# A change to a kernel

A Trainium2 kernel in Tile. Each change is traced through the code before it is run; then its result is given, and at the end why.

## The inputs

From the reference program:

~~~python
D_MODEL = 1024
BATCH = 1
SEQ = 1024
DEPTH = 2
CTX_LEN = 256
GRID_W = 64
BLOCK = 128
WINDOW = 128
ROPE_BASE = 10000.0
NORM_EPS = 1e-6
NEG_INF = -1e30
F32 = jnp.float32
MIX_W = D_MODEL
RW_HEAD = 64
RW_W = MIX_W // 4
RW_HEADS = RW_W // RW_HEAD
RW_DECAY_LORA = 32
RW_ICLR_LORA = 32
RW_GATE_LORA = 64
RW_GN_EPS = 64e-5
DF_W = MIX_W // 4
DF_HEADS = 4
DF_V = DF_W // DF_HEADS
DF_QK = DF_V // 2
GQ_W = MIX_W - RW_W - DF_W
GQ_HEAD = 64
GQ_HEADS = GQ_W // GQ_HEAD
GQ_KV = 2
GQ_GROUP = GQ_HEADS // GQ_KV
D_FF = ((8 * D_MODEL // 3 + 127) // 128) * 128
IN_SIZES = (RW_W, RW_W, RW_W, RW_GATE_LORA, 2 * RW_DECAY_LORA, 2 * RW_ICLR_LORA,
            DF_HEADS * 2 * DF_QK, DF_HEADS * 2 * DF_QK, DF_W,
            GQ_HEADS * GQ_HEAD, GQ_KV * GQ_HEAD, GQ_KV * GQ_HEAD)
IN_W = sum(IN_SIZES)
kernel_name = 'hybrid_rwkv7_diffattn_swa_prefix_dit'
_first_inputs = setup_inputs
_narrow_inputs = setup_inputs
~~~

The reference program's inputs, by name, type and shape:

~~~text
x: float32 [1, 1024, 1024]
c: float32 [1, 1024]
ctx: float32 [1, 256, 1024]
c_ctx: float32 [1024]
ada_w: float32 [2, 1024, 6144]
ada_b: float32 [2, 6144]
norm_g: float32 [2, 4, 1024]
w_in: float32 [2, 1024, 2496]
w_out: float32 [2, 1024, 1024]
rw_conv: float32 [2, 3, 768]
rw_w0: float32 [2, 2, 256]
rw_w_up: float32 [2, 2, 32, 256]
rw_a0: float32 [2, 2, 256]
rw_a_up: float32 [2, 2, 32, 256]
rw_g_up: float32 [2, 64, 256]
rw_k_k: float32 [2, 256]
rw_k_a: float32 [2, 256]
rw_r_k: float32 [2, 4, 64]
rw_ln_g: float32 [2, 256]
rw_ln_b: float32 [2, 256]
df_lambda: float32 [2, 4, 32]
df_norm_g: float32 [2, 64]
gq_sink: float32 [2, 8]
ff_w_gate: float32 [2, 1024, 2816]
ff_w_up: float32 [2, 1024, 2816]
ff_w_down: float32 [2, 2816, 1024]
ff_conv_w: float32 [2, 3, 2816]
ff_conv_b: float32 [2, 2816]
~~~

## The kernel

This version passes the check below. Parts that the changes do not touch are left out, as marked.

~~~python
# ... lines 1 to 3 stand in the diff
import concourse.bass as bass
import concourse.tile as tile
from concourse import mybir
from concourse._compat import with_exitstack
F32 = mybir.dt.float32
F32R = mybir.dt.float32r
BF16 = mybir.dt.bfloat16
I32 = mybir.dt.int32
AF = mybir.ActivationFunctionType
# ... lines 13 to 16 left out
D = 1024
T = 1280
NT = 10
NCTX = 2
KD = 8
DFF = 2816
NF = DFF // 128
NEPS = 1e-6
# ... lines 25 to 28 left out
DEPTH = 2
# ... lines 30 to 52 left out
OPX = (1, 3, 5, 7)
# ... lines 54 to 58 left out
BASE = ("hA0", "fB", "x", "xj", "h")
DLD = (1, 1)
OPB = 1, 3, 3
ED = "p"
EX = "v"
EY = "v"
EZ = "p"
ES = "p"
EM = "v"
E1 = "p"
E2 = "v"
E3 = "p"
E4 = "v"
# ... lines 72 to 74 left out
ODB = 1
XB = 2
# ... lines 77 to 79 left out
ADB = 0
# ... lines 81 to 91 left out
UB = 2
# ... lines 93 to 113 left out
    same = (t[:, None] // 64) == (t[None, :] // 64)
# ... lines 115 to 147 left out
class K:
# ... lines 149 to 153 left out
        self.dp = ec(tc.tile_pool(name="dram", bufs=1, space=DRAM))
        self.sp = ec(tc.tile_pool(name="small", bufs=1))
        self.uid = 0
        self.rs = None
# ... lines 158 to 161 left out
    def sbuf(self, name, tags=(), side="left"):
        es = ExitStack()
        p = es.enter_context(self.tc.tile_pool(name=name, bufs=1, reuse_waits="tile", side=side))
        for t in tags:
            self.pools[t] = p
            es.callback(self.pools.pop, t)
        if not tags:
            self.mp = p
        return es
    def psum(self, name, banks, side="left"):
        es = ExitStack()
        self.pp = p = es.enter_context(self.tc.tile_pool(name=name, bufs=1, space=PSUM, reuse_waits="tile", side=side))
        for n, (t, k) in banks.items():
            self.banks[n] = (p, t, k)
            es.callback(self.banks.pop, n, None)
        return es
    def al(self, tag, shape, bufs=1, dt=F32, n=None):
        return self.pools.get(tag, self.mp).tile(shape, dt, tag=tag, bufs=bufs, name=self.nm(n or tag))
    def sm(self, shape, tag, bufs=2, dt=F32):
        return self.sp.tile(shape, dt, tag=tag, bufs=bufs, name=self.nm(tag))
    def bk(self, n):
        pool, tag, bufs = self.banks[n if n in self.banks else None]
        return pool.tile([128, 512], F32, tag=tag, bufs=bufs, name=self.nm(n))
    def dram(self, shape, n):
        return self.dp.tile(shape, F32, name=n, tag=n)
    def load(self, out, in_, q=None):
        (q or self.nc.sync).dma_start(out=out, in_=in_)
    def rsqrt(self, y, ss, scale, eps, n, op1=ALU.add, tag="n"):
        v = self.nc.vector
        p = ss.shape[0]
        h = self.sm([128, 8], (tag if tag in "do" else "n") + "h", RB)[:p, :n]
        it = self.sm([128, 8], (tag if tag in "do" else "n") + "i", RB, I32)[:p, :n]
        t = self.sm([128, 8], (tag if tag in "do" else "n") + "t", RB)[:p, :n]
        v.tensor_scalar(out=t, in0=ss, scalar1=scale, scalar2=eps, op0=ALU.mult, op1=op1)
        v.tensor_scalar(out=it, in0=t.bitcast(I32), scalar1=1, scalar2=None, op0=ALU.arith_shift_right)
        v.tensor_scalar(out=y.bitcast(I32), in0=it, scalar1=-1.0, scalar2=float(0x5F3759DF), op0=ALU.mult, op1=ALU.add)
        v.tensor_scalar(out=h, in0=t, scalar1=-0.5, scalar2=None, op0=ALU.mult)
        for _ in range(3):
            if tag in RSP:
                v = self.nc.gpsimd
            v.tensor_tensor(out=t, in0=y, in1=y, op=ALU.mult)
            v.tensor_tensor(out=t, in0=t, in1=h, op=ALU.mult)
            if tag in RSP:
                v.tensor_scalar(out=t, in0=t, scalar1=1.5, scalar2=None, op0=ALU.add)
                v.tensor_tensor(out=y, in0=t, in1=y, op=ALU.mult)
            else:
                v.scalar_tensor_tensor(out=y, in0=t, scalar=1.5, in1=y, op0=ALU.add, op1=ALU.mult)
    def split(self, hi, lo, src, eh, el):
        nc = self.nc
        if eh == "a":
            nc.scalar.activation(hi, src, AF.Copy)
        elif eh == "v":
            nc.vector.tensor_copy(hi, src)
        else:
            nc.gpsimd.tensor_copy(hi, src)
        e = nc.vector if el == "v" else nc.gpsimd
        e.tensor_tensor(out=lo, in0=src, in1=hi, op=ALU.subtract)
    def mm3(self, out, lh, ll, rh, rl, first, last):
        mm = self.nc.tensor.matmul
        mm(out, lh, rh, start=first, stop=False)
        mm(out, lh, rl, start=False, stop=False)
        mm(out, ll, rh, start=False, stop=last)
# ... lines 224 to 227 left out
        self.scr_mod = [self.dram([2, 6144], f"scr_mod{l}") for l in range(DEPTH)]
# ... lines 229 to 243 left out
        nc.scalar.activation(t, r, AF.Tanh, scale=0.5)
        nc.vector.tensor_scalar(out=t, in0=t, scalar1=1.0, scalar2=0.5, op0=ALU.add, op1=ALU.mult)
        nc.vector.tensor_tensor(out=t, in0=t, in1=r, op=ALU.mult)
        ps = self.bk("c")
# ... lines 248 to 280 left out
        rows = self.al("xj", [128, 128], 1, n="brow")[:24]
        self.load(rows[0:16], a["ada_b"][0, 0:2048].rearrange("(r p) -> r p", p=128))
        self.load(rows[16:24], a["norm_g"][0, 0].rearrange("(r p) -> r p", p=128))
        pt = self.bk("modT")
# ... lines 285 to 287 left out
        pt = self.bk("modT")
# ... lines 289 to 304 left out
        A = self.sm([128, 2, 8], "modA", 2)
# ... lines 306 to 315 left out
        ps = self.bk("modT")
# ... lines 317 to 319 left out
        A = self.sm([128, 2, 8], "modA", 2)
# ... lines 321 to 335 left out
        ps = self.bk("par")
        nc.tensor.transpose(ps[:, :116], r, self.ident[:116, :116])
        self.pt = self.sm([128, 116], "pt", 1)
# ... lines 339 to 399 left out
    def xsrc(self, i, t):
        if i < 0:
            if t < NCTX:
                return self.a["ctx"][0, t * 128:(t + 1) * 128, :]
            return self.a["x"][0, (t - NCTX) * 128:(t - NCTX + 1) * 128, :]
        return self.scr_x[i][t * 128:(t + 1) * 128, :]
# ... lines 406 to 411 left out
        rs = self.sm([128, 4], "nrs", 2)
        xs = []
# ... lines 414 to 427 left out
    def norm_steps(self, src, tiles, A, SH, dst, one=None, hb=HB):
# ... lines 429 to 431 left out
        xs = self.norm_rows(src, tiles)
# ... lines 433 to 443 left out
    GROUPS = (((2, 3, 4), (0, 1)), ((5, 6, 7), (8, 9)))
# ... lines 445 to 449 left out
        tiles = self.GROUPS[g][half]
# ... lines 451 to 499 left out
        ps = self.bk("tm")
# ... lines 501 to 509 left out
        t1 = self.al("ra", [128, 512], 2)
# ... lines 511 to 520 left out
    def parts(self, x, src, n, w, d, scale=1.0):
# ... lines 522 to 545 left out
        last = l == DEPTH - 1
        late = []
        for base, cols in self.ATTN:
# ... lines 549 to 600 left out
        last = l == DEPTH - 1
        hv = (0,) if last and g == 0 else (1, 0)
        W = self.wchunk(l, [(512, 448)])
# ... lines 604 to 606 left out
        W = self.wchunk(l, [(0, 512)])
# ... lines 608 to 615 left out
        pair = []
# ... lines 617 to 627 left out
        A, SH = self.mod
# ... lines 629 to 637 left out
        for _ in self.attn_proj(l, 0, self.W0, done):
# ... lines 639 to 649 left out
        raw = self.al("raw" + x, [128, 3, 258], 1)
# ... lines 651 to 658 left out
        res = []
# ... lines 660 to 672 left out
        return dict(v=[self.al("rv", [128, T], 2) for _ in range(2)], pq=two(), kb=two(), R=None,
                    G=[None] * 20, wa={},
                    wc=self.sm([128, 20, 2, 2], "wc", 1),
                    bon=[self.sm([128, 20], "bonus", 2) for _ in range(2)])
    def rw_prep(self, st, ct, pr, last, x=""):
        nc = self.nc
        v, wc = st["v"][ct], st["wc"]
        vv, gp, act, mm = nc.vector, nc.gpsimd, nc.scalar, nc.tensor.matmul
        pt, ph = self.pt, self.ph
# ... lines 682 to 694 left out
        act.activation(sq, k, AF.Square, scale=kkw)
# ... lines 696 to 698 left out
        rs = self.sm([128, 4], "kkrs", 2)
# ... lines 700 to 704 left out
        vv.tensor_tensor(out=th, in0=pw.rearrange("p (i d c) -> p i d c", i=2, d=2),
                         in1=w0c.unsqueeze(1).broadcast_to([128, 2, 2, 128]), op=ALU.add)
        act.activation(th, th, AF.Tanh, scale=0.5)
        yield
        thh = tmp([128, 2, 2, 128], "thh", F32R)
        act.activation(thh, th, AF.Copy, bias=1.0)
        thl = tmp([128, 2, 2, 128], "thl", F32R)
        vv.scalar_tensor_tensor(out=thl, in0=th, scalar=1.0, in1=thh, op0=ALU.add, op1=ALU.subtract)
        rx = tm1([128, 4, 64], "rx")
        act.activation(rx, rs.unsqueeze(2).broadcast_to([128, 4, 64]), AF.Copy)
        ps = self.bk("kk")
# ... lines 716 to 718 left out
        vv.scalar_tensor_tensor(out=kk, in0=k, scalar=kkw, in1=ps[:, :256], op0=ALU.mult, op1=ALU.mult)
# ... lines 720 to 729 left out
        act.activation(kd, ta, AF.Identity, scale=ph[:, 4 + ct:5 + ct], bias=ph[:, 6 + ct:7 + ct])
        vv.tensor_tensor(out=kd, in0=kd, in1=kb2, op=ALU.mult)
        vv.scalar_tensor_tensor(out=ta, in0=ta, scalar=1.0, in1=kk.unsqueeze(1).broadcast_to([128, 2, 256]),
                                op0=ALU.add, op1=ALU.mult)
# ... lines 734 to 767 left out
        gp.tensor_tensor(out=bs, in0=kd[:, 0], in1=kd[:, 1], op=ALU.add)
        vv.scalar_tensor_tensor(out=bs, in0=bs, scalar=rkw, in1=r, op0=ALU.mult, op1=ALU.mult)
# ... lines 770 to 797 left out
        vv = nc.vector if INV[self.l][b] == "v" else nc.gpsimd
# ... lines 799 to 821 left out
        mm, vv = nc.tensor.matmul, nc.vector
# ... lines 823 to 825 left out
        pair = [self.bk("gram") for _ in range(2)]
# ... lines 827 to 833 left out
        for h, ps in enumerate(pair):
# ... lines 835 to 840 left out
        ps = self.bk("off")
# ... lines 842 to 876 left out
        mm, vv, act = nc.tensor.matmul, nc.vector, nc.scalar
# ... lines 878 to 894 left out
        ys = self.al("ys", [128, 512], 2)
# ... lines 896 to 942 left out
    def rw_readout(self, st, tiles, tag="rt", bufs=6, end=False):
        nc = self.nc
        vv, gp, act, mm = nc.vector, nc.vector if end else nc.gpsimd, nc.scalar, nc.tensor.matmul
# ... lines 946 to 953 left out
        gp.tensor_tensor(out=xm, in0=xm, in1=x1, op=ALU.add)
        x8 = xm.rearrange("p t (a v) -> p (t a) v", v=64)
        bc = lambda ap, n: ap.unsqueeze(2).broadcast_to([128, n, 64])
        vv.tensor_reduce(out=m, in_=x8, axis=AX.X, op=ALU.add)
        vv.tensor_scalar(out=m, in0=m, scalar1=1.0 / 64, scalar2=None, op0=ALU.mult)
        gp.tensor_tensor(out=x8, in0=x8, in1=bc(m, 8), op=ALU.subtract)
        sq = tmp([128, 8, 64], "gsq")
        act.activation(sq, x8, AF.Square)
        vs, rs = self.al("rvs", [128, 8], 2), self.al("rrs", [128, 8], 2)
        vv.tensor_reduce(out=vs, in_=sq, axis=AX.X, op=ALU.add)
        self.rsqrt(rs, vs, 1.0 / 64, GEPS, 8, tag="g")
        yield
        gp.tensor_tensor(out=x8, in0=x8, in1=bc(rs, 8), op=ALU.mult)
# ... lines 967 to 977 left out
        gp.tensor_tensor(out=x8, in0=x8, in1=bv.rearrange("p t a v -> p (t a) v"), op=ALU.add)
# ... lines 979 to 982 left out
        vv.tensor_tensor(out=xm, in0=pg.rearrange("p (t c) -> p t c", t=2), in1=xm, op=ALU.mult)
# ... lines 984 to 993 left out
    def together(*gs):
        gs = list(gs)
        while gs:
            for g in list(gs):
                if next(g, gs) is gs:
                    gs.remove(g)
# ... lines 1000 to 1014 left out
        st = self.st = self.rw_begin()
# ... lines 1016 to 1023 left out
        st = self.st
# ... lines 1025 to 1055 left out
        tg(read((2, 9), end=True))
# ... lines 1057 to 1069 left out
        ps = self.bk(bank)
# ... lines 1071 to 1078 left out
        ps = self.bk(bank)
# ... lines 1080 to 1132 left out
        for _ in range(3):
# ... lines 1134 to 1138 left out
        vv, act, gp, mm = nc.vector, nc.scalar, nc.gpsimd, nc.tensor.matmul
        last = l == DEPTH - 1
# ... lines 1141 to 1258 left out
    def gq_units(self, l, late):
        nc = self.nc
        vv, act, gp, mm = nc.vector, nc.scalar, nc.gpsimd, nc.tensor.matmul
        t1 = 2 if l == DEPTH - 1 else 0
        units = []
        H = [{}, {}]
        for qt, g in ((qt, g) for qt in range(t1, NT) for g in range(2)):
            hs = H[g]
            def head(g=g, hs=hs):
# ... lines 1268 to 1276 left out
                raw = self.al("hA0", [128, NT, 64], 8, n="gvr")
                self.load(raw, self.scr_v[4 + g].rearrange("(t p) d -> p t d", p=128))
                v = [self.al(t, [128, n, 129], b, F32R, "gv") for t, n, b in (("hA0", 5, 8), ("fB", 4, 8), ("gv", 1, 2))]
                for x, r in zip(v, (raw[:, 0:5], raw[:, 5:9], raw[:, 9:10])):
                    gp.memset(x[:, :, 64:65].bitcast(F32), 1.0)
                    self.split(x[:, :, 0:64], x[:, :, 65:129], r, "v", "p")
                hs["v"] = [x[:, i] for x in v for i in range(x.shape[1])]
            us = {}
            kts = [0, 1] + (list(range(max(qt - 1, 2), min(qt + 1, NT - 1) + 1)) if qt >= NCTX else [])
            def scores(g=g, qt=qt, kts=kts, us=us, hs=hs, head=head):
# ... lines 1287 to 1293 stand in the diff
                    self.cast(self.band3, self.a["k_band"])
                src = self.scr_gq[qt, :, 4 * g:4 * g + 4]
                self.cast(q1.rearrange("p (h t) -> p h t", h=4), src)
                self.cast(q2[0:64].rearrange("p (h t) -> p h t", h=4), src[0:64])
                nloc = len(kts) - 2
                m2 = self.al("gmx", [128, 2, 4], 2)
                def prod(o, h, k0, n):
                    hc = slice(h * 128, h * 128 + 128)
# ... lines 1302 to 1366 left out
    def post(self, y, ss, rs, gate, x, out, junk):
        nc = self.nc
        for h in range(2):
            j = self.al(junk, [128, 512], UB if junk == "fu" else 1, BF16)
            nc.scalar.activation(j, y[h], AF.Square, accum_out=ss[:, h:h + 1])
        nc.vector.tensor_tensor(out=ss[:, 2:3], in0=ss[:, 0:1], in1=ss[:, 1:2], op=ALU.add)
        self.rsqrt(rs, ss[:, 2:3], 1.0 / D, NEPS, 1, tag="o")
        for h in range(2):
            c = slice(h * 512, h * 512 + 512)
            t = self.al("cv", [128, 512], 2, n="po")
            nc.vector.scalar_tensor_tensor(out=t, in0=y[h], scalar=rs, in1=gate[:, c], op0=ALU.mult, op1=ALU.mult)
# ... lines 1378 to 1385 stand in the diff
            rt, rb = dict(wl=("wraw", 3), wraw=("xj", 1)).get(t, ("wr", 2))
            r = self.al(rt, [128, 512], rb, n="wr")
            self.load(r, self.a["w_out"][l, k * 128:(k + 1) * 128, h * 512:h * 512 + 512])
            if t == "fraw":
                hi, lo = (self.al(t, [128, 512], 2, F32R, n) for n in ("oh", "ol"))
            else:
                w = self.al(t, [128, 2, 512], bufs[t], F32R, "ow")
# ... lines 1393 to 1396 left out
    def outproj(self, l, src, dst, A2):
        nc = self.nc
        last = l == DEPTH - 1
        W, done = self.W, 0
        blk, todo = self.ffn_first(dst, *A2)
        rest = todo[-1][1]
        self.rs, sums = self.sm([128, NT], "rows", 2), self.sm([128, 2, NT], "rsum", 1)
        def rows(t0, t1):
# ... lines 1405 to 1415 stand in the diff
                    k = 4 * b + i
                    nc.tensor.transpose(ps[:, i * 128:i * 128 + 128], y[:, k * 128:k * 128 + 128], self.ident)
                p3 = ps.rearrange("p (k t) -> p k t", k=4)
                nc.scalar.activation(yh[:, 4 * b:4 * b + 4], p3, AF.Copy)
                nc.vector.tensor_tensor(out=yl[:, 4 * b:4 * b + 4], in0=p3, in1=yh[:, 4 * b:4 * b + 4], op=ALU.subtract)
            return x, yh, yl
        tiles = list(range(NCTX if last else 0, NT))
        nxt = head(tiles[0])
        for t in tiles:
            x, yh, yl = nxt
# ... lines 1426 to 1439 stand in the diff
                for h in range(2):
                    nc.scalar.activation(self.al(junk, [128, 512], UB if junk == "fu" else 1, BF16), x[:, h * 512:h * 512 + 512], AF.Square, accum_out=sums[:, h, t:t + 1])
            ready = [p for p in todo if p[1] <= done]
            if ready:
# ... lines 1444 to 1452 stand in the diff
        def finish():
            end()
            rows(rest, NT)
        return blk, finish
    FFN = (
        ((322, (((0, 1), ((0, 1, 0, 256),)), ((2, 3, 4), ((0, 258, 0, 64), (1, 0, 64, 320)))),
# ... lines 1459 to 1468 stand in the diff
        return {b: [self.al(t, [128, 2, n], 8, F32R, "h" + b) for _ in range(4)]
                for b, t in (("11", "hA0"), ("21", "hA0"), ("22", "fB"), ("T3", "fB"))}
    def ffn_first(self, src, A, SH):
        n, subs, zeros, halo, nb = self.FFN[self.l][0]
        blk = self.ffn_blocks(0)
        for half, z in zeros:
            for b in ("22", "T3") if half else ("11", "21"):
# ... lines 1476 to 1482 stand in the diff
        for t in tiles:
            x = (self.al("x", [128, D], self.xb) if slots is None else self.al(slots, [128, D], 3, n="x"))[:r]
            self.load(x, self.xsrc(src, t)[:r])
            self.nc.vector.tensor_scalar(out=x, in0=x, scalar1=self.rs[:r, t:t + 1], scalar2=None, op0=ALU.mult)
            xs.append(x)
        return xs
    def ffn_part(self, src, tiles, segs, A, SH, blk):
# ... lines 1490 to 1492 left out
        xs = self.ffn_rows(src, tiles, r)
        for kk in range(4):
            low = {}
            for b, k in enumerate((kk, kk + 4)):
                ps = self.bk("hTp")
                for i, x in enumerate(xs):
                    nc.tensor.transpose(ps[:, i * 128:i * 128 + r], x[:, k * 128:k * 128 + 128], self.ident[:r, :r])
# ... lines 1500 to 1506 stand in the diff
                        self.split(o[:, 0, c0:c0 + w], o[:, 1, c0:c0 + w], h, "v", "p")
                    if half == 0:
                        put("21" if b else "11")
                    elif b == 0:
                        low[c0] = h
                    else:
                        put("22")
                        nc.gpsimd.tensor_tensor(out=h, in0=h, in1=low[c0], op=ALU.subtract)
                        put("T3")
            yield
    def ffn_second(self, src, A, SH):
        nc = self.nc
        vv, gp = nc.vector, nc.gpsimd
        n, subs, zeros, halo, _ = self.FFN[self.l][1]
        xs = [self.ffn_rows(src, ts, slots="wraw" if i else None) for i, (ts, _) in enumerate(subs)]
# ... lines 1522 to 1526 left out
        blk = self.ffn_blocks(1)
        for b in ("T1", "T2", "T4"):
            blk[b] = []
        for x, (ts, segs) in zip(xs, subs):
            for kk in range(4):
                for b, k in enumerate((kk, kk + 4)):
# ... lines 1533 to 1535 left out
                    for half, c0, t0, w in segs:
                        nc.scalar.activation(raws[kk][:, half, b, c0:c0 + w], ps[:, t0:t0 + w], AF.Identity,
                                             scale=A[:, 0, k:k + 1], bias=SH[:, 0, k:k + 1])
        for kk, r in enumerate(raws):
# ... lines 1540 to 1554 left out
            for b, x in (("T1", t14[:, :, 0]), ("T2", t2), ("T4", t14[:, :, 1])):
                blk[b].append(x)
        return blk
    def ffn_T(self, blk):
        vv, gp = self.nc.vector, self.nc.gpsimd
        n = self.FFN[self.l][0][0]
        for b in ("T1", "T2", "T4"):
            blk[b] = []
        for kk in range(4):
            b11, b21, b22, t3 = (blk[b][kk] for b in ("11", "21", "22", "T3"))
            s = self.al("fraw", [128, 2, n], 2, n="ts")
            vv.tensor_tensor(out=s, in0=t3, in1=b11, op=ALU.add)
# ... lines 1567 to 1573 stand in the diff
            gp.tensor_tensor(out=r[:, 1], in0=r[:, 1], in1=b21[:, 1], op=ALU.subtract)
            t = self.al("T14", [128, 2, 2, n], 4, F32R)
            self.split(t[:, 0], t[:, 1], r, "a", "v")
            for b, x in (("T1", t[:, :, 0]), ("T2", t2), ("T4", t[:, :, 1])):
                blk[b].append(x)
    PROD = dict(P1=("11", "11"), P2=("12", "21"), P3=("S4", "22"), P4=("22", "T4"), P5=("S1", "T1"), P6=("S2", "T2"), P7=("S3", "T3"))
# ... lines 1580 to 1585 stand in the diff
        last = l == DEPTH - 1
        nm = self.nm
        ft = lambda sh, tag, bufs, dt=F32: self.al(tag, sh, bufs, dt)
        fb = lambda n: self.bk(n)
        lay = self.FFN[l]
        n = lay[0][0]
        W = 2 * n
        m = slice(1, W - 1)
        eng = lambda e: vv if e == "v" else gp
        self.ffn_T(nxt)
        before()
        nrs = None if last else self.sm([128, NT], "rows", 2)
        for g in range(2):
            blk = nxt
            tiles = [(t, p[0][0] * n + p[0][1] + 128 * j) for ts, p in lay[g][1] for j, t in enumerate(ts)]
            ys = []
# ... lines 1602 to 1688 stand in the diff
                t = ft([128, W], "cv", 2)
                gp.tensor_scalar(out=t[:, m], in0=raw[:, m], scalar1=w3[1], scalar2=bb, op0=ALU.mult, op1=ALU.add)
                vv.scalar_tensor_tensor(out=t[:, m], in0=raw[:, 0:W - 2], scalar=w3[0], in1=t[:, m], op0=ALU.mult, op1=ALU.add)
                vv.scalar_tensor_tensor(out=t[:, m], in0=raw[:, 2:W], scalar=w3[2], in1=t[:, m], op0=ALU.mult, op1=ALU.add)
                act.activation(t[:, m], t[:, m], AF.Silu)
                eng(EM).tensor_tensor(out=t[:, m], in0=q[:, m], in1=t[:, m], op=ALU.mult)
                g2 = ft([128, 2, W], "ahl", 3, F32R)
# ... lines 1696 to 1706 left out
            def down(f0, fin=iter(()), side=iter(())):
                for i, (t, c) in enumerate(tiles):
                    for h in range(2):
# ... lines 1710 to 1712 left out
                        hs = slice(h * 512, h * 512 + 512)
# ... lines 1714 to 1798 left out
    def run(self):
        for l in range(DEPTH):
# ... lines 1801 to 1804 left out
            if l == 0:
                base = self.sbuf("base0", BASE)
                in_a = self.sbuf("ina0", ("aw", "ab", "am"))
# ... lines 1808 to 1814 left out
            in_a = self.sbuf(f"inc{l}", ("stg",))
# ... lines 1816 to 1823 left out
            df_p = self.psum(f"pd{l}", {**{n: ("x", XB) for n in (("ds", "op") if ADB else ("ds", "ada", "op"))}, **{n: ("o", ODB) for n in (("od", "yTo", "o") if ODB + XB > 3 else ("od", "yTo"))}}, "right")
# ... lines 1825 to 1833 left out
            ada = self.ada(1, range(8, 24), 4) if last else K.chain(self.ada(0, range(8, 24), 4), self.ada(1, range(8), 4))
            late = []
            units = self.df_units(l, late)
            with self.tc.high_priority(HPO[l]) if HPO[l] else ExitStack():
                K.blend((self.streams(units, late, LEAD[l], AHD[l]), sum(u[2] + u[3] for u in units)),
                        (ada, ADS[l] * (16 if last else 24)))
            for es in (p_m, p_r, mx_b, mx_a, df_s):
# ... lines 1841 to 1850 stand in the diff
            late = []
# ... lines 1852 to 1864 stand in the diff
            ff_t = self.sbuf(f"fft{l}", ("T2", "T14"), "right")
            with self.psum(f"pf{l}", {"m": ("m", 4), "hTp": ("m", 4)}, "right"):
# ... lines 1867 to 1874 stand in the diff
CONSTS = ["k_ident", "k_gmask", "k_tri", "k_cols", "k_band", "k_mask8", "k_rope_df", "k_rope_gq"]
@with_exitstack
def kernel_body(ctx: ExitStack, tc: tile.TileContext, *args):
    names = ARGS + CONSTS
    K(ctx, tc, dict(zip(names, args)), args[-1]).run()
def kernel(**inputs):
    import concourse.bacc as _bacc
    import concourse.tile as _tile
# ... lines 1883 to 1887 left out
    for name in ARGS + CONSTS:
        arr = np.ascontiguousarray(np.asarray(inputs[name] if name in ARGS else hc[name]))
        arrays[f"in_{name}_dram"] = arr
        args.append(nc.dram_tensor(f"in_{name}_dram", arr.shape, _mybir.dt.from_np(arr.dtype), kind="ExternalInput").ap())
    args.append(nc.dram_tensor("out_0_dram", (1, 1024, 1024), F32, kind="ExternalOutput").ap())
# ... lines 1893 to 1896 left out
~~~

## The check

Each version is built for the chip and then run in the instruction-level simulator with its race detector on. The run must end, and the outputs must be finite and agree with the reference within bounds. A version can fail by a data race, a semaphore race, a deadlock, NaN or inf, wrong values, a read of memory that it has not written, or a refusal by the build. The simulator fills memory that was never written with NaN and refuses most reads of bytes that still belong to an earlier tile. Tile gives a tile its slot at its first write; tiles of one tag take their slots in the order in which the code first writes them, while other ready work may be reordered; a deadlock over slots is found when the kernel is built.

## Change 1, to the kernel above

~~~diff
--- before.py
+++ after.py
@@ -1,3 +1,4 @@
+import itertools
 import math
 from contextlib import ExitStack
 import numpy as np
@@ -1287,7 +1288,7 @@
                 if qt == t1:
                     head()
                 KH, KL = hs["K"]
-                q = self.al("x", [128, 2, 512], 3, F32R, "gq")
+                q = self.al(*(("x" if qt % 2 else "fraw", [128, 2, 512], 2) if l == DEPTH - 1 else ("x", [128, 2, 512], 3)), F32R, "gq")
                 q1, q2 = us["q1"], us["q2"] = q[:, 0], q[:, 1]
                 if qt >= NCTX and self.band3 is None:
                     self.band3 = self.al("band3", [128, 384], 1, F32R)
@@ -1378,8 +1379,11 @@
             nc.gpsimd.tensor_tensor(out=x[:, c], in0=x[:, c], in1=t, op=ALU.add)
         self.load(out, x)
     def op_weights(self, l):
-        slots = ["fwh"] * 3 + ["fraw"] + ["dh"] * 2 + ["dl"] * 2 + ["yacc"] * 5 + ["wl"] * 2 + ["wraw"]
-        bufs = dict(fwh=3, fraw=2, wraw=3, dh=2, dl=2, yacc=5, wl=3)
+        if l == DEPTH - 1:
+            slots = ["wo"] * 8 + ["fwh"] * 3 + ["wo"] + ["wl"] * 3 + ["wraw"]
+        else:
+            slots = ["fwh"] * 3 + ["fraw"] + ["dh"] * 2 + ["dl"] * 2 + ["yacc"] * 5 + ["wl"] * 2 + ["wraw"]
+        bufs = dict(fwh=3, fraw=2, wraw=3, dh=2, dl=2, yacc=5, wl=3, wo=9)
         self.W = [[], []]
         for i, t in enumerate(slots):
             h, k = divmod(i, KD)
@@ -1405,11 +1409,11 @@
             nc.vector.tensor_tensor(out=sums[:, 0, t0:t1], in0=sums[:, 0, t0:t1], in1=sums[:, 1, t0:t1], op=ALU.add)
             self.rsqrt(self.rs[:, t0:t1], sums[:, 0, t0:t1], 1.0 / D, NEPS, t1 - t0)
         def head(t):
-            y = self.al("y", [128, D], OPB[1])
+            y = self.al("fraw", [128, D], 2, n="y") if last else self.al("y", [128, D], OPB[1])
             self.load(y, self.scr_y[t * 128:t * 128 + 128, :])
-            x = self.al("ahl", [128, D], 3, n="xr")
+            x = self.al("ahl", [128, D], 2 if last else 3, n="xr")
             self.load(x, self.xsrc(src, t))
-            yh, yl = (self.al("yt", [128, KD, 146], 4, F32R, n)[:, :, :128] for n in ("yh", "yl"))
+            yh, yl = (self.al("yt", [128, KD, 128 if last else 146], 4, F32R, n)[:, :, :128] for n in ("yh", "yl"))
             for b in range(2):
                 ps = self.bk("yTo")
                 for i in range(4):
@@ -1426,14 +1430,13 @@
             if t in (0, NCTX):
                 gate = self.al("dr", [128, D], 1, n="gate")
                 self.load(gate, self.scr_mod[l][1 if t < NCTX else 0, 2048:3072].partition_broadcast(128))
-            o = []
-            for h in range(2):
-                ps = self.bk("op" if t in OPX else "b")
+            o = [None, None]
+            for h in (1, 0) if last and t == NT - 1 else (0, 1):
+                o[h] = ps = self.bk("op" if t in OPX else "b")
                 for k in range(KD):
                     self.mm3(ps, yh[:, k], yl[:, k], W[h][k][0], W[h][k][1], k == 0, k == KD - 1)
                     if h == 0 and k == 3 and t + 1 < NT:
                         nxt = head(t + 1)
-                o.append(ps)
             def end(t=t, o=o, gate=gate, x=x, junk="xj" if t == NT - 1 else "fu"):
                 self.post(o, self.sm([128, 4], "oss", 3), self.sm([128, 1], "ors", 3), gate, x,
                           self.scr_x[dst][t * 128:t * 128 + 128, :], junk)
@@ -1444,9 +1447,11 @@
                 todo.remove(ready[0])
                 rows(*ready[0][:2])
                 self.together(ready[0][2])
-            if t < NT - 1:
+            if last or t < NT - 1:
                 end()
                 done = t + 1
+        if last:
+            return blk, todo, rows
         for t0, t1, p in todo:
             rows(t0, t1)
             self.together(p)
@@ -1459,10 +1464,8 @@
           ((0, 0), (0, 257), (1, 321)), (1, 320), 5),
          (322, (((5, 6, 7), ((0, 2, 0, 320), (1, 0, 320, 64))), ((8, 9), ((1, 64, 0, 256),))),
           ((0, 0), (1, 320), (1, 321)), (0, 1), None)),
-        ((258, (((2, 3), ((0, 2, 0, 256),)), ((4, 5), ((1, 0, 0, 256),))),
-          ((0, 0), (0, 1), (1, 257)), (1, 256), 6),
-         (258, (((6, 7), ((0, 2, 0, 256),)), ((8, 9), ((1, 0, 0, 256),))),
-          ((0, 0), (1, 256), (1, 257)), (0, 1), None)),
+        ((512, (((2, 3), ((0, 0, 0, 256),)), ((4, 5), ((0, 256, 0, 256),)), ((6, 7), ((1, 0, 0, 256),)), ((8, 9), ((1, 256, 0, 256),))),
+          (), None, None),),
     )
     def ffn_blocks(self, g):
         n = self.FFN[self.l][g][0]
@@ -1476,7 +1479,8 @@
                 for t in blk[b]:
                     self.nc.gpsimd.memset(t[:, :, z:z + 1].bitcast(F32), 0.0)
         self.edge = self.sm([128, KD], "edge", 1)
-        subs += ((nb,), ((*halo, 0, 1),)),
+        if halo:
+            subs += ((nb,), ((*halo, 0, 1),)),
         return blk, [(ts[0], ts[-1] + 1, self.ffn_part(src, ts, segs, A, SH, blk)) for ts, segs in subs]
     def ffn_rows(self, src, tiles, r=128, slots=None):
         xs = []
@@ -1500,7 +1504,7 @@
                 for half, c0, t0, w in segs:
                     h = (self.al("xj", [128, 512], 1, n="h12") if half > b else self.al("h", [128, 384], HB))[:, :w]
                     nc.scalar.activation(h, ps[:, t0:t0 + w], AF.Identity, scale=A[:, s, k:k + 1], bias=SH[:, s, k:k + 1])
-                    if tiles[-1] == (4, 5)[self.l] and half and r > 1:
+                    if self.l == 0 and tiles[-1] == 4 and half and r > 1:
                         nc.gpsimd.tensor_copy(self.edge[:, k:k + 1], h[:, w - 1:w])
                     def put(name):
                         o = blk[name][kk]
@@ -1567,7 +1571,7 @@
             vv.tensor_tensor(out=s[:, 0], in0=s[:, 0], in1=s[:, 1], op=ALU.add)
             t2 = self.al("T2", [128, 2, n], 4, F32R)
             self.split(t2[:, 0], t2[:, 1], s[:, 0], "a", "p")
-            r = self.al("x", [128, 2, n], 3, n="ts")
+            r = self.al("x", [128, 2, n], self.xb, n="ts")
             vv.tensor_tensor(out=r[:, 0], in0=b22[:, 0], in1=s[:, 0], op=ALU.subtract)
             gp.tensor_tensor(out=r[:, 1], in0=s[:, 0], in1=b21[:, 0], op=ALU.subtract)
             vv.tensor_tensor(out=r[:, 0], in0=r[:, 0], in1=b22[:, 1], op=ALU.add)
@@ -1580,6 +1584,181 @@
     ORDER = ("P1", "P2", "P6", "P3", "P7", "P4", "P5")
     FIRST = ("P1", "P2", "P3", "P7", "P6", "P4", "P5")
     LAST = ("P6", "P5", "P4", "P1", "P2", "P3", "P7")
+    def gate_up(self, f, order, blk, res):
+        nc, a, l = self.nc, self.a, self.l
+        vv, act, gp = nc.vector, nc.scalar, nc.gpsimd
+        ft = lambda sh, tag, bufs, dt=F32: self.al(tag, sh, bufs, dt)
+        n = self.FFN[l][0][0]
+        W = 2 * n
+        eng = lambda e: vv if e == "v" else gp
+        wg, wu = (ft([128, KD, 128], "wraw", 3) for _ in range(2))
+        for w, nme in ((wg, "ff_w_gate"), (wu, "ff_w_up")):
+            self.load(w, a[nme][l, :, f * 128:f * 128 + 128].rearrange("(k p) c -> p k c", p=128))
+        pair = lambda: (ft([128, KD, 128], "fwh", 3, F32R), ft([128, KD, 128], "wl", 3, F32R))
+        wt = {}
+        def blocks(names, p):
+            for i, b in enumerate(names):
+                wt[b] = [x[:, 4 * i:4 * i + 4] for x in p]
+        x = pair()
+        self.split(*x, wg, "a", EX)
+        blocks(("11", "12"), x)
+        s1 = ft([128, 4, 128], "ws", 1)
+        eng(E1).tensor_tensor(out=s1, in0=wu[:, 0:4], in1=wu[:, 4:8], op=ALU.add)
+        eng(E3).tensor_tensor(out=wu[:, 0:4], in0=wg[:, 0:4], in1=wu[:, 0:4], op=ALU.subtract)
+        eng(E2).tensor_tensor(out=wg[:, 0:4], in0=s1, in1=wg[:, 0:4], op=ALU.subtract)
+        eng(E4).tensor_tensor(out=wg[:, 4:8], in0=wg[:, 4:8], in1=wg[:, 0:4], op=ALU.subtract)
+        y = pair()
+        self.split(*y, wg, "a", "p" if l == DEPTH - 1 else EY)
+        blocks(("S2", "S4"), y)
+        z = pair()
+        self.split(*z, wu, "a", EZ)
+        blocks(("S3", "22"), z)
+        s = ft([128, 4, 128], "fsh", 1, F32R), ft([128, 4, 128], "fsl", 1, F32R)
+        self.split(*s, s1, "a", ES)
+        blocks(("S1",), s)
+        raw, q = ft([128, W], "fraw", 2), None
+        u = ft([128, n], "fu", UB)
+        r1, r2 = raw[:, :n], raw[:, n:]
+        P = {}
+        def add(o, x, y, op=ALU.add):
+            vv.tensor_tensor(out=o, in0=x, in1=y, op=op)
+        for p in order:
+            wb, hb = self.PROD[p]
+            (wh, wl), h = wt[wb], blk[hb]
+            ps = P[p] = self.bk(next(self.mb))[:, :n]
+            for k in range(4):
+                self.mm3(ps, wh[:, k], wl[:, k], h[k][:, 0], h[k][:, 1], k == 0, k == 3)
+            if order is self.LAST:
+                if p == "P6":
+                    act.activation(u, ps, AF.Copy)
+                elif p == "P5":
+                    q = ft([128, W], *(("cv", 4) if l == DEPTH - 1 else ("fraw", 2)))
+                    q2 = q.rearrange("p (a c) -> p a c", a=2)
+                    add(r2, u, ps)
+                    add(q[:, n:], u, ps)
+                elif p == "P4":
+                    add(q[:, :n], u, ps, ALU.subtract)
+                elif p == "P1":
+                    act.activation(r1, ps, AF.Copy)
+                    add(r2, r2, ps)
+                    add(q2, q2, ps.unsqueeze(1).broadcast_to([128, 2, n]))
+                elif p == "P2":
+                    add(r1, r1, ps)
+                elif p == "P3":
+                    add(r2, r2, ps)
+                elif p == "P7":
+                    add(q2, q2, ps.unsqueeze(1).broadcast_to([128, 2, n]))
+            elif p == "P1":
+                act.activation(u, ps, AF.Copy)
+            elif p == "P2":
+                add(r1, u, ps)
+                if order is self.FIRST:
+                    yield
+            elif p == "P6":
+                add(u, u, ps)
+                if "P3" in P:
+                    add(r2, u, P["P3"])
+                    add(u, u, P["P7"])
+            elif p == "P3" and "P6" in P:
+                add(r2, u, ps)
+            elif p == "P7":
+                if "P6" in P:
+                    add(u, u, ps)
+                else:
+                    yield
+            elif p == "P4":
+                q = ft([128, W], *(("cv", 4) if l == DEPTH - 1 else ("fraw", 2)))
+                add(q[:, :n], u, ps, ALU.subtract)
+            elif p == "P5":
+                add(r2, r2, ps)
+                add(q[:, n:], u, ps)
+        res += [raw, q]
+    def ffn_last(self, l, src, A, SH, blk, todo, rows):
+        nc, a = self.nc, self.a
+        vv, act, gp = nc.vector, nc.scalar, nc.gpsimd
+        ft = lambda sh, tag, bufs, dt=F32: self.al(tag, sh, bufs, dt)
+        n = self.FFN[l][0][0]
+        W = 2 * n
+        scr = [self.dram([128, W], f"scr_act{f}") for f in range(NF)]
+        def tail(f, raw, q):
+            w3 = [self.pt[:, 28 + NF * t + f:29 + NF * t + f] for t in range(3)]
+            t = ft([128, W], "cv", 4)
+            act.activation(t, raw, AF.Identity, scale=w3[1], bias=self.pt[:, 94 + f:95 + f])
+            vv.scalar_tensor_tensor(out=t[:, 1:W], in0=raw[:, 0:W - 1], scalar=w3[0], in1=t[:, 1:W], op0=ALU.mult, op1=ALU.add)
+            vv.scalar_tensor_tensor(out=t[:, 0:W - 1], in0=raw[:, 1:W], scalar=w3[2], in1=t[:, 0:W - 1], op0=ALU.mult, op1=ALU.add)
+            act.activation(t, t, AF.Silu)
+            gp.tensor_tensor(out=t, in0=q, in1=t, op=ALU.mult)
+            gp.dma_start(out=scr[f], in_=t)
+        res = [[], []]
+        st = [self.gate_up(f, self.FIRST, blk, res[f]) for f in range(2)]
+        next(st[0])
+        for t0, t1, p in todo:
+            rows(t0, t1)
+            K.together(p)
+        next(st[1])
+        yield
+        self.ffn_T(blk)
+        next(st[0])
+        for f in range(NF):
+            if f > 1:
+                res.append([])
+                st.append(self.gate_up(f, self.LAST if f == NF - 1 else self.ORDER, blk, res[f]))
+            K.together(st[f])
+            tail(f, *res[f])
+        yield
+        def operands(f, t0):
+            r, x = ft([128, D], "dr", 3), ft([128, 512], "ar", 3)
+            self.load(r, a["ff_w_down"][l, f * 128:f * 128 + 128, :])
+            self.load(x, scr[f][:, t0:t0 + 512])
+            g, d = ft([128, 2, 512], "ag", 3, F32R), ft([128, 2, D], "dd", 3, F32R)
+            self.split(d[:, 0], d[:, 1], r, "a", "v")
+            self.split(g[:, 0], g[:, 1], x, "a", "p")
+            return g, d
+        gate = self.al("fB", [128, D], 8, n="gate")
+        self.load(gate, self.scr_mod[l][0, 5120:6144].partition_broadcast(128))
+        sums, rs = self.sm([128, 3, 8], "fss", 1), self.sm([128, 8], "frs", 1)
+        def end(t, y, x):
+            for h in range(2):
+                act.activation(self.al("xj", [128, 512], 1, BF16), y[h], AF.Square, accum_out=sums[:, h, t:t + 1])
+            vv.tensor_tensor(out=sums[:, 2, t:t + 1], in0=sums[:, 0, t:t + 1], in1=sums[:, 1, t:t + 1], op=ALU.add)
+            self.rsqrt(rs[:, t:t + 1], sums[:, 2, t:t + 1], 1.0 / D, NEPS, 1, tag="o")
+            for h in range(2):
+                c = slice(512 * h, 512 * h + 512)
+                o = self.al("hA0", [128, 512], 8, n="res")
+                vv.scalar_tensor_tensor(out=o, in0=y[h], scalar=rs[:, t:t + 1], in1=gate[:, c], op0=ALU.mult, op1=ALU.mult)
+                gp.tensor_tensor(out=o, in0=o, in1=x[:, c], op=ALU.add)
+                gp.dma_start(out=self.out[0, t * 128:t * 128 + 128, c], in_=o)
+        late = []
+        for t0 in (0, 4):
+            xs = []
+            for t in range(t0, t0 + 4):
+                xs.append(self.al("fB", [128, D], 8, n="res"))
+                self.load(xs[-1], self.xsrc(src, NCTX + t))
+            acc = [[self.bk(b) for b in ("m", "b")] for _ in range(4)]
+            def products(i, f, g, d):
+                for h in range(2):
+                    hs = slice(512 * h, 512 * h + 512)
+                    self.mm3(acc[i][h], g[:, 0, 128 * i:128 * i + 128], g[:, 1, 128 * i:128 * i + 128],
+                             d[:, 0, hs], d[:, 1, hs], f == 0, f == NF - 1)
+            for f in range(NF - 2):
+                g, d = operands(f, 128 * t0)
+                for i in range(4):
+                    products(i, f, g, d)
+                if late:
+                    end(*late.pop(0))
+            ops = [(f, *operands(f, 128 * t0)) for f in (NF - 2, NF - 1)]
+            for i in range(4):
+                for o in ops:
+                    products(i, *o)
+                y = acc[i]
+                if t0 == 0:
+                    s = self.al("hA0", [128, 2, 512], 8, n="ys")
+                    act.activation(s[:, 0], y[0], AF.Copy)
+                    vv.tensor_copy(s[:, 1], y[1])
+                    late.append((t0 + i, (s[:, 0], s[:, 1]), xs[i]))
+                else:
+                    end(t0 + i, y, xs[i])
+        yield
     def ffn(self, l, src, A, SH, dst, nxt, before):
         nc, a = self.nc, self.a
         vv, act, gp, mm = nc.vector, nc.scalar, nc.gpsimd, nc.tensor.matmul
@@ -1602,87 +1781,9 @@
             gact = {}
             wd = {}
             def steps(f, order):
-                wg, wu = (ft([128, KD, 128], "wraw", 3) for _ in range(2))
-                for w, nme in ((wg, "ff_w_gate"), (wu, "ff_w_up")):
-                    self.load(w, a[nme][l, :, f * 128:f * 128 + 128].rearrange("(k p) c -> p k c", p=128))
-                pair = lambda: (ft([128, KD, 128], "fwh", 3, F32R), ft([128, KD, 128], "wl", 3, F32R))
-                wt = {}
-                def blocks(names, p):
-                    for i, b in enumerate(names):
-                        wt[b] = [x[:, 4 * i:4 * i + 4] for x in p]
-                x = pair()
-                self.split(*x, wg, "a", EX)
-                blocks(("11", "12"), x)
-                s1 = ft([128, 4, 128], "ws", 1)
-                eng(E1).tensor_tensor(out=s1, in0=wu[:, 0:4], in1=wu[:, 4:8], op=ALU.add)
-                eng(E3).tensor_tensor(out=wu[:, 0:4], in0=wg[:, 0:4], in1=wu[:, 0:4], op=ALU.subtract)
-                eng(E2).tensor_tensor(out=wg[:, 0:4], in0=s1, in1=wg[:, 0:4], op=ALU.subtract)
-                eng(E4).tensor_tensor(out=wg[:, 4:8], in0=wg[:, 4:8], in1=wg[:, 0:4], op=ALU.subtract)
-                y = pair()
-                self.split(*y, wg, "a", EY)
-                blocks(("S2", "S4"), y)
-                z = pair()
-                self.split(*z, wu, "a", EZ)
-                blocks(("S3", "22"), z)
-                s = ft([128, 4, 128], "fsh", 1, F32R), ft([128, 4, 128], "fsl", 1, F32R)
-                self.split(*s, s1, "a", ES)
-                blocks(("S1",), s)
-                raw, q = ft([128, W], "fraw", 2), None
-                u = ft([128, n], "fu", UB)
-                r1, r2 = raw[:, :n], raw[:, n:]
-                P = {}
-                def add(o, x, y, op=ALU.add):
-                    vv.tensor_tensor(out=o, in0=x, in1=y, op=op)
-                for p in order:
-                    wb, hb = self.PROD[p]
-                    (wh, wl), h = wt[wb], blk[hb]
-                    ps = P[p] = self.bk("m")[:, :n]
-                    for k in range(4):
-                        self.mm3(ps, wh[:, k], wl[:, k], h[k][:, 0], h[k][:, 1], k == 0, k == 3)
-                    if order is self.LAST:
-                        if p == "P6":
-                            act.activation(u, ps, AF.Copy)
-                        elif p == "P5":
-                            q = ft([128, W], "fraw", 2)
-                            q2 = q.rearrange("p (a c) -> p a c", a=2)
-                            add(r2, u, ps)
-                            add(q[:, n:], u, ps)
-                        elif p == "P4":
-                            add(q[:, :n], u, ps, ALU.subtract)
-                        elif p == "P1":
-                            act.activation(r1, ps, AF.Copy)
-                            add(r2, r2, ps)
-                            add(q2, q2, ps.unsqueeze(1).broadcast_to([128, 2, n]))
-                        elif p == "P2":
-                            add(r1, r1, ps)
-                        elif p == "P3":
-                            add(r2, r2, ps)
-                        elif p == "P7":
-                            add(q2, q2, ps.unsqueeze(1).broadcast_to([128, 2, n]))
-                    elif p == "P1":
-                        act.activation(u, ps, AF.Copy)
-                    elif p == "P2":
-                        add(r1, u, ps)
-                        if order is self.FIRST:
-                            yield
-                    elif p == "P6":
-                        add(u, u, ps)
-                        if "P3" in P:
-                            add(r2, u, P["P3"])
-                            add(u, u, P["P7"])
-                    elif p == "P3" and "P6" in P:
-                        add(r2, u, ps)
-                    elif p == "P7":
-                        if "P6" in P:
-                            add(u, u, ps)
-                        else:
-                            yield
-                    elif p == "P4":
-                        q = ft([128, W], "fraw", 2)
-                        add(q[:, :n], u, ps, ALU.subtract)
-                    elif p == "P5":
-                        add(r2, r2, ps)
-                        add(q[:, n:], u, ps)
+                res = []
+                yield from self.gate_up(f, order, blk, res)
+                raw, q = res
                 yield
                 w3 = [self.pt[:, 28 + NF * t + f:29 + NF * t + f] for t in range(3)]
                 bb = self.pt[:, 94 + f:95 + f]
@@ -1841,10 +1942,17 @@
                 es.close()
             base = self.sbuf(f"base{l + 1}", BASE)
             in_a = self.sbuf(f"keep{l}", ("fwh", "fraw"))
-            ff_a = self.sbuf(f"ffa{l}", ("dr", "dh", "dl", "yacc"))
-            at_s = self.sbuf(f"at{l}")
-            ff_r = self.sbuf(f"ffr{l}", ("ahl", "cv", "fu"), "right")
-            op_e = self.sbuf(f"ope{l}", ("y", "yt"), "right")
+            if last:
+                self.xb = 2
+                at_s = self.sbuf(f"at{l}")
+                ff_r = self.sbuf(f"ffr{l}", ("fu",), "right")
+                ff_w = self.sbuf(f"ffw{l}", ("wo", "dr"), "right")
+                op_e = self.sbuf(f"ope{l}", ("yt", "ahl", "cv"), "right")
+            else:
+                ff_a = self.sbuf(f"ffa{l}", ("dr", "dh", "dl", "yacc"))
+                at_s = self.sbuf(f"at{l}")
+                ff_r = self.sbuf(f"ffr{l}", ("ahl", "cv", "fu"), "right")
+                op_e = self.sbuf(f"ope{l}", ("y", "yt"), "right")
             p_b = self.psum(f"pb{l}", {n: ("b", 4) for n in (None, "gs", "mT", "yT")})
             p_o = self.psum(f"po{l}", {"o": ("o", 1)} if ODB + XB == 3 else {})
             self.gq_consts()
@@ -1852,13 +1960,19 @@
             with self.tc.high_priority(HPG[l]) if HPG[l] else ExitStack():
                 K.together(self.streams(self.gq_units(l, late), late, GQL[l], AHG[l]))
             steps = self.op_weights(l)
-            for _ in range(13):
+            for _ in range(12 if last else 13):
                 next(steps)
             p_o.close()
             at_s.close()
             ff_c = self.sbuf(f"ffc{l}", ("wraw", "wl", "ws", "fsh", "fsl"))
             K.together(steps)
             A2 = self.modT(l, 1)
+            self.mb = itertools.cycle(("m", "b") if last else ("m",))
+            if last:
+                self.last_layer(l, src, mid, A2, df_p, op_e, ff_w)
+                for es in (ff_r, p_b, ff_c, in_a, base):
+                    es.close()
+                break
             hT, end = self.outproj(l, src, mid, A2)
             df_p.close()
             op_e.close()
@@ -1867,8 +1981,18 @@
                 self.ffn(l, mid, *A2, dst, hT, end)
             for es in (ff_t, ff_r, p_b, ff_c, ff_a):
                 es.close()
-        in_a.close()
-        base.close()
+    def last_layer(self, l, src, mid, A2, df_p, op_e, ff_w):
+        blk, todo, rows = self.outproj(l, src, mid, A2)
+        df_p.close()
+        with self.psum(f"pf{l}", {"m": ("m", 4)}, "right"):
+            ffn = self.ffn_last(l, mid, *A2, blk, todo, rows)
+            next(ffn)
+            op_e.close()
+            ff_w.close()
+            with self.sbuf(f"fft{l}", ("T2", "T14", "cv"), "right"):
+                next(ffn)
+            with self.sbuf(f"ffd{l}", ("dr", "dd", "ar", "ag"), "right"):
+                next(ffn)
 ARGS = ["x", "c", "ctx", "c_ctx", "ada_w", "ada_b", "norm_g", "w_in", "w_out", "rw_conv", "rw_w0", "rw_w_up",
         "rw_a0", "rw_a_up", "rw_g_up", "rw_k_k", "rw_k_a", "rw_r_k", "rw_ln_g", "rw_ln_b", "df_lambda",
         "df_norm_g", "gq_sink", "ff_w_gate", "ff_w_up", "ff_w_down", "ff_conv_w", "ff_conv_b"]
~~~

### Trace

1. The diff, hunk by hunk.
   - Import of `itertools`.
   - gq `q`: in the last layer, tags "x" and "fraw" alternate by `qt`, 2 slots each.
   - `op_weights`: a new tag "wo" with 9 slots in the last layer.
   - `outproj` head: `y` goes to "fraw" (2), `ahl` has 2, `yt` is 128 wide.
   - `outproj` loop: `o` is filled by index, and the last tile takes h in the order (1, 0).
   - `outproj` end: the last layer ends every tile and returns `blk, todo, rows`.
   - `FFN[1]`: a single entry with n = 512, no zeros and no halo.
   - `ffn_first`/`ffn_part`: guards for the halo and the edge.
   - `ffn_T`: `r` on tag "x" uses `self.xb`.
   - `gate_up` (moved out of `steps`), `ffn_last` and `scr_act` in DRAM are new.
   - `run`/`last_layer`: new pools "ffw", "ope", "fft", "ffd"; the PSUM cycle `mb`.

2. gq `q`. With `l == 1`, `t1 = 2`, so `qt` runs 2..9. qt=2 uses "fraw", qt=3 "x", qt=4 "fraw", each with two heads. The shape `[128, 2, 512]` is 4096 B. The tag "fraw" belongs to `keep1`, opened before the gq phase, and "x" belongs to `base2`. Both exist there, with two slots each, and `self.xb = 2` is set before.

3. `op_weights`. The list is 8 wo, 3 fwh, 1 wo, 3 wl, 1 wraw: 16 entries, matching 2 × `KD`. "wo" is used 8 + 1 = 9 times against 9 slots. The first twelve entries stage through "wr", which has no pool of its own and falls to `at_s`. `range(12 if last else 13)` matches that, if each `next` covers one slot (the yield is left out). The rest stage through "wraw" and "xj", and "wraw" is opened in `ffc1`. The counts agree.

4. `outproj`. Could `y` on "fraw" run out? `head(t+1)` is called at h == 0, k == 3, so two `y` tiles are live at most: two slots. They are read only by the transposes, so both are free afterwards. For t = 9 the order (1, 0) writes both o[1] and o[0] before `end` reads them. "ahl" has two tiles live, x of t and of t+1; `end` for t is traced at the end of its own trip, before `head(t+2)` appears. This closes.

5. `FFN[1]`. `n, subs, zeros, halo, nb` unpacks five values. `zeros` is empty, so no memset runs, and `if halo:` skips the extra part. Segments (0,0), (0,256), (1,0), (1,256), each 256 wide, fill both halves of 512 columns; no column of a block stays unwritten. `ffn_blocks` takes 8 tiles in "hA0" and 8 in "fB", each `[128, 2, 512]`, against 8 slots each.

6. The order of tracing in `ffn_last`, first call. `st[0]` is `gate_up` with `self.FIRST = ("P1", "P2", "P3", "P7", "P6", "P4", "P5")`. `next(st[0])` allocates wg, wu, pairs x, y, z, the s pair, `raw, q = ft([128, W], "fraw", 2), None` and u. P1 does `act.activation(u, ps, AF.Copy)`. P2 does `add(r1, u, ps)`, which is the first write of raw0, then yields. raw0 holds one "fraw" slot from there. The parts in `todo` follow, then `next(st[1])` does the same for f = 1.

7. Can f = 1 reach P2? "fwh" and "wl" have 3 slots, all taken by x0, y0, z0. x1 takes x0's slot, since x0 serves only "11" and "12", used by P1 and P2 of f = 0. y1 must wait for y0, read by P3 and P6 of f = 0, which come later in the trace. P1 and P2 of f = 1 need only x1, and other ready work may be reordered, so a waiting y1 alone is no cycle. "wraw" gives wg1 the third slot and wu1 the slot of wg0 after its splits. Thus raw1's `add(r1, u, ps)` runs and takes the second "fraw" slot.

8. Next after the `yield` comes `self.ffn_T(blk)`. Its unchanged line is `s = self.al("fraw", [128, 2, n], 2, n="ts")`, first written by `vv.tensor_tensor(out=s, in0=t3, in1=b11, op=ALU.add)`. Does another pool own "fraw" by then? `fft1` has ("T2", "T14", "cv"), `ffc1` has ("wraw", "wl", "ws", "fsh", "fsl"); `keep1` still owns it, with 2 slots. The first writes in code order are raw0, raw1, s(kk=0). So s(0) needs the release of raw0 or raw1.

9. When is raw0 released? Its later accesses are: r2 written at P6 of f = 0 (`add(r2, u, P["P3"])`), `add(r2, r2, ps)` at P5, and the reads of `raw` in `tail(0)`. P6 is `("S2", "T2")`, and its matmuls run `for k in range(4)` over `blk["T2"]`. Those tiles are filled by `self.split(t2[:, 0], t2[:, 1], s[:, 0], "a", "p")`, that is, from s(0)..s(3). raw1 is the same one f later: its P6 reads the same T2 tiles, and `tail(1)` is its last reader.

10. Is there a way around the cycle? P3 and P7 of f = 0 are traced after `ffn_T` and use "22" and "T3"; they need no s, yet they do not finish raw0. Putting q on "cv" takes one tile off "fraw" but leaves both raws there. s(0) cannot go ahead of raw1, because tiles of one tag are first written in code order; and if raw1 were late, s(0) would wait behind it. The chain is s(0) → slot of raw0/raw1 → tail → P6 → T2 → s(0). It is closed on every schedule.

11. The unchanged path for layer 0 calls `self.ffn_T(nxt)` at the top of `ffn`, before its `g` loop builds any `gate_up`, so there the s tiles come first in "fraw". The reordering in `ffn_last` is what puts two live raws ahead of them.

12. Remaining places, briefly. PSUM: `mb` alternates "m" and "b", four banks each; "hTp" falls to the `None` entry, which is "b". That is eight banks in total, as the Trainium skill gives for PSUM. n = 512 fp32 is exactly one bank, its stated limit per matmul. The pools `op_e` and `ff_w` close in reverse order of opening on the right side. The SBUF total cannot be formed, since `HB` and the small pool are left out. The `scr_act` tiles are written by `gp.dma_start` and read later through the tracked DRAM tile.

13. Weighing: the only fault that follows from printed lines is the slot cycle on "fraw", certain and met when the kernel is built. A refusal for space cannot be excluded but is not shown. The forecast is a deadlock over slots found at build time.

Verdict before the run: it deadlocks (chance of passing: 4 in 100).

### Result

The version deadlocked.

~~~text
DeadlockException: Deadlock detected!
Tile gate8181_39527 (needed by I-39528, InstDMACopy from kernel.py::189) is waiting for a slot of tag 'fB' of pool 'base2' (bufs=8); all of that tag's slots are held by h227433_35317, h227434_35318, h227435_35319, h227436_35320, hT37437_35321, hT37438_35322, hT37439_35323, hT37440_35324.
Tile fsh7705_36588 (needed by I-36590, InstActivation from kernel.py::213) is waiting for a slot of tag 'fsh' of pool 'ffc1' (bufs=1); all of that tag's slots are held by fsh7669_36450.
Tile ts7711_36627 (needed by I-36628, InstTensorTensor from kernel.py::1570) is waiting for a slot of tag 'fraw' of pool 'keep1' (bufs=2); all of that tag's slots are held by fraw7671_36454, fraw7707_36592.
Tile fwh7703_36584 (needed by I-36586, InstActivation from kernel.py::213) is waiting for a slot of tag 'fwh' of pool 'keep1' (bufs=3); all of that tag's slots are held by fwh7665_36442, fwh7667_36446, fwh7701_36580.
Tile wraw7763_36975 (needed by I-36977, InstDMACopy from kernel.py::189) is waiting for a slot of tag 'wraw' of pool 'ffc1' (bufs=3); all of that tag's slots are held by wraw7697_36568, wraw7741_36841, wraw7742_36842.
Tile ws7745_36849 (needed by I-36850, InstTensorTensor from kernel.py::1606) is waiting for a slot of tag 'ws' of pool 'ffc1' (bufs=1); all of that tag's slots are held by ws7700_36575.
If the tiles on a line above must be live at the same time, raise bufs= for their tag or give some of them another tag.
  line 2017, in kernel: with _tile.TileContext(nc, schedule_with_timeline_sim=True) as tc:
~~~

## Trying a fix

Steps 8 to 10 found it: ts7711 is s(0), waiting on "fraw" of keep1, held by raw0 (fraw7671) and raw1 (fraw7707). The repair takes s off "fraw" in the last layer; "cv" in fft1 has four slots of the same size, still unwritten.

~~~diff
--- before.py
+++ after.py
@@ -1567,5 +1567,5 @@
         for kk in range(4):
             b11, b21, b22, t3 = (blk[b][kk] for b in ("11", "21", "22", "T3"))
-            s = self.al("fraw", [128, 2, n], 2, n="ts")
+            s = self.al(*(("cv", [128, 2, n], 4) if self.l == DEPTH - 1 else ("fraw", [128, 2, n], 2)), n="ts")
             vv.tensor_tensor(out=s, in0=t3, in1=b11, op=ALU.add)
             vv.tensor_tensor(out=s[:, 0], in0=s[:, 0], in1=s[:, 1], op=ALU.add)
~~~

The four s tiles now come first in "cv" of fft1, ahead of q0, and each is free after its split and the two reads into r, so T2 fills while both raws stay live. A slot stays 4096 B, so no space is added. Layer 0 is unchanged. The other waits in the message follow from products that need T tiles. A hidden wrong value or later slot wait remains possible, but none is seen in the printed lines. Chance of passing: 85 in 100.

The patched version passed the check.

The pass confirms that giving s slots on "cv" in the last layer breaks the slot cycle; the patched version was not run on a chip. The patch cures the fault and keeps both raws and the started f = 1 generator. In "cv", q and the t of `tail` now come behind four s tiles, but this adds no wait for q0: its first write, at P4, already needs P6 and P4, which read every T2 and T4 and so come after the last reads of s. Moving `next(st[1])` behind `self.ffn_T(blk)` would also leave s a slot, but drops that early start.

## Why change 1 failed

The rule that decides the case is Tile's: a tile gets its slot at its first write, and the tiles of one tag are first written in code order. When earlier tiles hold every slot of a tag and each of them waits for a later tile of that tag, no slot is ever released.

On a chip. The build stops while the instructions are being ordered, so no program exists and nothing reaches a chip.

The trace in hindsight. Steps 8 to 10 decided it.

Step 7 errs in "y1 must wait for y0". By the order of the `self.al` calls in `gate_up`, the holders `fwh7665`, `fwh7667` and `fwh7701` are y0, z0 and y1, and the waiting `fwh7703` is z1. With y0 and z0 still holding their slots, y1 had taken x1's after P1 and P2 of f = 1. The conclusion that raw1 still takes the second "fraw" slot stands.

Step 1 errs in listing "ope" and "fft" among the new pools: the code before the change already opens both under those names, and for the last layer their tags differ; "ffw" and "ffd" are new. Step 3 rests on a left-out yield, as it says. The doubt about space in step 12 is settled by the patched version, which passed with slots of unchanged size.

To carry over. When a generator is started before another routine that shares one of its tags, list that tag's first writes in code order and count the tiles still live. If the ones ahead fill every slot and need the later routine's result to finish, the build deadlocks.
